# A change to a kernel

A Trainium2 kernel in Tile. Each change is traced through the code before it is run; then its result is given, and at the end why.

## The reference

~~~python
import numpy as np
def setup_inputs():
    B, S, N, D = (16, 4096, 2048, 512)
    return {'x': np.random.randn(B, S, D).astype(np.float32), 'indices': np.sort(np.stack([np.random.choice(S, N, replace=False) for _ in range(B)]), axis=1).astype(np.int64), 'w': np.random.randn(D, D).astype(np.float32)}
def reference(x, indices, w):
    B, S, D = x.shape
    N = indices.shape[1]
    b_idx = np.arange(B)[:, None]
    gathered = x[b_idx, indices, :].copy()
    cs = np.cumsum(gathered, axis=1)
    return np.matmul(cs, w).astype(np.float32)
import numpy as _np_drawn
_drawn = setup_inputs
def setup_inputs():
    _np_drawn.random.seed(137565180)
    return _drawn()
~~~

## The kernel

This version passes the check below.

~~~python
from contextlib import ExitStack
import concourse.bass as bass
import concourse.tile as tile
from concourse import bass_utils, mybir
from concourse._compat import with_exitstack
P = 128
FP32 = mybir.dt.float32
FP16 = mybir.dt.float16
U32 = mybir.dt.uint32
class Lane:
    def __init__(self, eng):
        self.eng = eng
        self.seen = {}
    def need(self, sem, value):
        if value > 0 and self.seen.get(sem.num, 0) < value:
            self.eng.wait_ge(sem, value)
            self.seen[sem.num] = value
@with_exitstack
def kernel_body(
    ctx: ExitStack,
    tc: tile.TileContext,
    x: bass.AP,
    indices: bass.AP,
    w: bass.AP,
    out: bass.AP,
):
    nc = tc.nc
    B, S, D = x.shape
    N = indices.shape[1]
    R = 2
    Q = P // R
    DC = D // P
    NT = N // P
    T = B * NT
    G = T // R
    GB = NT // R
    KI = T // P
    FIRST = 2 * R
    NG = 16
    NH = 4
    NA = 4
    NB = 2
    NC = 4
    NO = 8
    LOOP = 4
    AH = 2
    assert D == 512 and N % (R * P) == 0 and T % P == 0
    x_flat = x.rearrange("b s d -> (b s) d")
    const = ctx.enter_context(tc.tile_pool(name="const", bufs=1))
    ps = ctx.enter_context(tc.tile_pool(name="ps", bufs=1, space=bass.MemoryType.PSUM))
    idx_first = const.tile([P, FIRST, 2], U32)
    idx64 = const.tile([P, KI, 2 * P], U32)
    idxf = const.tile([P, KI, P], FP32)
    idxg = const.tile([P, KI, P], U32)
    w32 = const.tile([P, DC, D], FP32)
    w16 = const.tile([P, DC, D], FP16)
    ut = const.tile([P, R, Q], FP16)
    ident = const.tile([P, P], FP32)
    zeros = const.tile([P, D], FP16)
    spare = const.tile([P, 1], FP16)
    g32 = [const.tile([P, R, D], FP32, name=f"g32_{i}") for i in range(NG // R)]
    g16 = [const.tile([P, R, D], FP16, name=f"g16_{i}") for i in range(NH)]
    cst = [const.tile([P, DC, R, P], FP16, name=f"cst{i}") for i in range(NC)]
    ob = [const.tile([P, R, D], FP32, name=f"ob{i}") for i in range(NO)]
    pa = [ps.tile([P, DC, R, Q], FP32, name=f"pa{i}") for i in range(NA)]
    pb = [ps.tile([P, R, D], FP32, name=f"pb{i}") for i in range(NB)]
    ctx.enter_context(tc.tile_critical(no_gpsimd_drain=True))
    def sem(name):
        return tc.alloc_semaphore(name)
    s_z, s_ut, s_wc, s_if, s_pt, s_prep, s_c0, s_c1 = (
        sem(f"s_{n}") for n in ("z", "ut", "wc", "if", "pt", "prep", "c0", "c1")
    )
    s_first = [sem(f"s_first{k}") for k in range(2)]
    s_w = [sem(f"s_w{c}") for c in range(DC)]
    s_idx = [sem(f"s_idx{k}") for k in range(KI)]
    s_el = [sem(f"s_el{j}") for j in range(R)]
    s_ol = [sem(f"s_ol{j}") for j in range(R)]
    s_g = [sem(f"s_g{i}") for i in range(NG)]
    s_o = [sem(f"s_o{i}") for i in range(NO)]
    s_c = sem("s_c")
    s_a = sem("s_a")
    s_d = sem("s_d")
    s_b = sem("s_b")
    s_e = sem("s_e")
    pool, pe, dve, act, sp = (
        Lane(e) for e in (nc.gpsimd, nc.tensor, nc.vector, nc.scalar, nc.sync)
    )
    def gather(t):
        g, r = divmod(t, R)
        if g >= NG // R:
            pool.need(s_c0, R)
            pool.need(s_c, g - NG // R)
        if t < FIRST:
            pool.need(s_first[g], 16)
            ap = idx_first[:, t, 0:1]
        else:
            pool.need(s_prep, t // P + 1)
            ap = idxg[:, t // P, t % P : t % P + 1]
        nc.gpsimd.indirect_dma_start(
            out=g32[g % (NG // R)][:, r, :],
            out_offset=None,
            in_=x_flat,
            in_offset=bass.IndirectOffsetOnAxis(ap=ap, axis=0),
            element_offset=(t // NT) * S * D,
        ).then_inc(s_g[t % NG], 16)
    def cast(g):
        for t in range(R * g, R * g + R):
            act.need(s_g[t % NG], 16 * (t // NG + 1))
        act.need(s_a, R * (g - NH + 1))
        nc.scalar.copy(out=g16[g % NH][:], in_=g32[g % (NG // R)][:]).then_inc(s_c, 1)
    def cast_tile(t, done):
        g, r = divmod(t, R)
        act.need(s_g[t % NG], 16 * (t // NG + 1))
        act.need(s_a, R * (g - NH + 1))
        nc.scalar.copy(out=g16[g % NH][:, r], in_=g32[g % (NG // R)][:, r]).then_inc(done, 1)
    def sums(t, first=0):
        g, r = divmod(t, R)
        if isinstance(first, int):
            if g in (0, G - 1):
                pe.need(s_c1 if g else s_c0, r + 1)
            else:
                pe.need(s_c, g)
            pe.need(s_ut, 4)
            pe.need(s_d, t - NA + 1)
        elif r == 0:
            nc.tensor.wait_ge(s_c, first + g)
        for c in range(DC):
            mm = nc.tensor.matmul(
                out=pa[t % NA][:, c],
                lhsT=g16[g % NH][:, r, c * P : (c + 1) * P],
                rhs=ut[:],
                start=(c == 0),
                stop=(c == DC - 1),
            )
        mm.then_inc(s_a, 1)
    def carry(t):
        g, r = divmod(t, R)
        dve.need(s_b, R * (g - NC + 1))
        dve.need(s_a, t + 1)
        dst = cst[g % NC][:, :, :, r * Q : (r + 1) * Q]
        if t % NT == 0:
            nc.vector.tensor_copy(out=dst, in_=pa[t % NA][:]).then_inc(s_d, 1)
            return
        e = (r - 1) % R
        last = cst[(t - 1) // R % NC][:, :, R - 1, e * Q + Q - 1 : e * Q + Q]
        dve.need(s_d, t)
        nc.vector.tensor_tensor(
            out=dst,
            in0=pa[t % NA][:],
            in1=last.unsqueeze(2).broadcast_to([P, DC, R, Q]),
            op=mybir.AluOpType.add,
        ).then_inc(s_d, 1)
    def project(g, j, first=0):
        if isinstance(first, int):
            pe.need(s_wc, DC)
            pe.need(s_d, R * (g + 1))
            pe.need(s_e, g - NB + 1)
        elif j == 0:
            nc.tensor.wait_ge(s_d, R * first + R * (g + 1))
            nc.tensor.wait_ge(s_e, first + (g - NB + 1))
        for c in range(DC):
            mm = nc.tensor.matmul(
                out=pb[g % NB][:, j],
                lhsT=cst[g % NC][:, c, j, :],
                rhs=w16[:, c, :],
                start=(c == 0),
                stop=(c == DC - 1),
            )
        mm.then_inc(s_b, 1)
    def drain(g):
        act.need(s_o[g % NO], 16 * (g // NO))
        act.need(s_b, R * (g + 1))
        nc.scalar.copy(out=ob[g % NO][:], in_=pb[g % NB][:]).then_inc(s_e, 1)
    def store(g):
        b, h = divmod(g, GB)
        dst = out[b, h * R * P : (h + 1) * R * P, :].rearrange("(p j) d -> p j d", j=R)
        sp.need(s_e, g + 1)
        nc.sync.dma_start(out=dst, in_=ob[g % NO][:]).then_inc(s_o[g % NO], 16)
    def drain_last(j, lane, copy):
        g = G - 1
        lane.need(s_o[g % NO], 16 * (g // NO))
        lane.need(s_b, R * g + j + 1)
        copy(out=ob[g % NO][:, j], in_=pb[g % NB][:, j]).then_inc(s_el[j], 1)
    def store_last():
        b, h = divmod(G - 1, GB)
        dst = out[b, h * R * P : (h + 1) * R * P, :].rearrange("(p j) d -> p j d", j=R)
        for j in range(R):
            sp.need(s_el[j], 1)
            nc.sync.dma_start(out=dst[:, j], in_=ob[(G - 1) % NO][:, j]).then_inc(s_ol[j], 16)
    with nc.allow_non_contiguous_dma(reason="a few indices, one per partition"):
        for k, eng in enumerate((nc.sync, nc.scalar)):
            t = k * R
            eng.dma_start(
                out=idx_first[:, t : t + R, :],
                in_=indices[0, t * P : (t + R) * P]
                .bitcast(U32)
                .rearrange("(t p w) -> p t w", p=P, w=2),
            ).then_inc(s_first[k], 16)
    idx_rows = indices.bitcast(U32).rearrange("b (t q) -> (b t) q", q=2 * P)
    for k in range(KI):
        nc.sync.dma_start(
            out=idx64[:, k, :], in_=idx_rows[k * P : (k + 1) * P, :]
        ).then_inc(s_idx[k], 16)
    for c in range(DC):
        nc.sync.dma_start(out=w32[:, c, :], in_=w[c * P : (c + 1) * P, :]).then_inc(s_w[c], 16)
    for g in range(G - 1):
        store(g)
    store_last()
    for g in range(G - NO, G - 1):
        sp.need(s_o[g % NO], 16 * (g // NO + 1))
    for j in range(R):
        sp.need(s_ol[j], 16)
    nc.gpsimd.memset(ident[:], 1.0).then_inc(s_ut, 1)
    nc.gpsimd.memset(ut[:], 1.0).then_inc(s_ut, 1)
    pool.need(s_ut, 2)
    nc.gpsimd.affine_select(
        out=ident[:],
        in_=ident[:],
        compare_op=mybir.AluOpType.is_equal,
        fill=0.0,
        base=0,
        pattern=[[-1, P]],
        channel_multiplier=1,
    ).then_inc(s_ut, 1)
    nc.gpsimd.affine_select(
        out=ut[:],
        in_=ut[:],
        compare_op=mybir.AluOpType.is_ge,
        fill=0.0,
        base=0,
        pattern=[[1, R], [R, Q]],
        channel_multiplier=-1,
    ).then_inc(s_ut, 1)
    for t in range(T):
        gather(t)
    nc.gpsimd.drain()
    def busy(n):
        pe.need(s_z, 1)
        for _ in range(n):
            nc.tensor.matmul(
                out=pb[NB - 1][:, R - 1], lhsT=zeros[:, :P], rhs=zeros[:], start=True, stop=True
            )
    nc.vector.memset(zeros[:], 0.0).then_inc(s_z, 1)
    for k in range(KI):
        dve.need(s_idx[k], 16)
        nc.vector.tensor_copy(out=idxf[:, k, :], in_=idx64[:, k, 0::2]).then_inc(s_if, 1)
    busy(9)
    for k in range(KI):
        pe.need(s_ut, 3)
        pe.need(s_if, k + 1)
        nc.tensor.transpose(
            out=pb[k % NB][:, 0, :P], in_=idxf[:, k, :], identity=ident[:]
        ).then_inc(s_pt, 1)
    busy(10)
    for k in range(KI):
        dve.need(s_pt, k + 1)
        nc.vector.tensor_copy(out=idxg[:, k, :], in_=pb[k % NB][:, 0, :P]).then_inc(s_prep, 1)
    for c in range(DC // 2, DC):
        dve.need(s_w[c], 16)
        nc.vector.tensor_copy(out=w16[:, c, :], in_=w32[:, c, :]).then_inc(s_wc, 1)
    for t in range(T):
        carry(t)
    drain_last(0, dve, nc.vector.tensor_copy)
    def step(g, first=0):
        for j in range(R):
            project(g, j, first)
            if not isinstance(first, int) or g + AH < G:
                sums(R * (g + AH) + j, first)
    for t in range(R):
        sums(t)
    pe.need(s_prep, KI)
    for j in range(R):
        project(0, j)
        sums(R + j)
    for t in range(2 * R, R * (AH + 1)):
        sums(t)
    for g in range(1, LOOP):
        step(g)
    with nc.tensor.Fori(LOOP, G - LOOP, LOOP) as first:
        for g in range(LOOP):
            step(g, first)
    for g in range(G - LOOP, G - AH - 1):
        step(g)
    project(G - 3, 0)
    project(G - 3, 1)
    sums(T - 2)
    project(G - 2, 0)
    sums(T - 1)
    project(G - 2, 1)
    project(G - 1, 0)
    project(G - 1, 1)
    act.need(s_z, 1)
    nc.scalar.copy(out=spare[:], in_=zeros[:, :1])
    for c in range(DC // 2):
        act.need(s_w[c], 16)
        nc.scalar.copy(out=w16[:, c, :], in_=w32[:, c, :]).then_inc(s_wc, 1)
    for t in range(R):
        cast_tile(t, s_c0)
    for g in range(1, AH + 1):
        cast(g)
    for g in range(G - 1):
        if g + AH + 1 < G - 1:
            cast(g + AH + 1)
        elif g + AH + 1 == G - 1:
            for t in range(T - R, T):
                cast_tile(t, s_c1)
        drain(g)
    drain_last(1, act, nc.scalar.copy)
_INS = ['x', 'indices', 'w']
_OUTS = [((16, 2048, 512), 'float32')]
def kernel(**inputs):
    import numpy as _np
    import concourse.bacc as _bacc
    import concourse.tile as _tile
    from concourse import mybir as _mybir
    from concourse.bass_utils import run_bass_kernel_spmd as _run
    nc = _bacc.Bacc("TRN2", target_bir_lowering=False, num_devices=1)
    arrays, args = {}, []
    for name in _INS:
        a = _np.ascontiguousarray(inputs[name])
        if a.dtype.kind in "iu":
            a = a.astype(_np.int64)
        arrays[f"in_{name}_dram"] = a
        args.append(nc.dram_tensor(f"in_{name}_dram", a.shape, _mybir.dt.from_np(a.dtype), kind="ExternalInput").ap())
    for i, (shape, dtype) in enumerate(_OUTS):
        dt = _mybir.dt.from_np(_np.dtype(dtype))
        args.append(nc.dram_tensor(f"out_{i}_dram", shape, dt, kind="ExternalOutput").ap())
    with _tile.TileContext(nc) as tc:
        kernel_body(tc, *args)
    r = _run(nc, [arrays], core_ids=[0])
    got = tuple(r.results[0][f"out_{i}_dram"] for i in range(len(_OUTS)))
    return got[0]
~~~

## The check

Each version is built for the chip and then run in the instruction-level simulator with its race detector on. The run must end, and the outputs must be finite and agree with the reference within bounds. A version can fail by a data race, a semaphore race, a deadlock, NaN or inf, wrong values, a read of memory that it has not written, or a refusal by the build. The simulator fills memory that was never written with NaN and refuses most reads of bytes that still belong to an earlier tile. Tile gives a tile its slot at its first write; tiles of one tag take their slots in the order in which the code first writes them, while other ready work may be reordered; a deadlock over slots is found when the kernel is built. The race detector takes semaphore waits and drains, with what follows from them, as order. Queue order serves between TensorE's matmuls and transposes, except in the row-tile case below; on another engine it does not order a compute instruction's write after an earlier compute instruction's read, whatever the distance. It also counts as data races, when nothing orders them, two engines on one PSUM bank and 32-partition quadrant, reads included; two matmuls from different row tiles of one tiling mode into one bank and quadrant; and two Pool instructions in which different Q7 cores both read or both write the same 16 partitions, the cores being counted from each operand's start partition. A wait on an engine's compute instruction covers its earlier compute instructions. Most reads of SBUF or PSUM bytes last written under another tensor's name are refused, padding included.

## Change 1, to the kernel above

~~~diff
--- before.py
+++ after.py
@@ -38,13 +38,12 @@
     FIRST = 2 * R
     NG = 16
     NH = 4
-    NA = 4
+    NA = 2
     NB = 2
     NC = 4
     NO = 8
-    LOOP = 4
     AH = 2
-    assert D == 512 and N % (R * P) == 0 and T % P == 0
+    assert R == 2 and D == 512 and N % (R * P) == 0 and T % P == 0
     x_flat = x.rearrange("b s d -> (b s) d")
     const = ctx.enter_context(tc.tile_pool(name="const", bufs=1))
     ps = ctx.enter_context(tc.tile_pool(name="ps", bufs=1, space=bass.MemoryType.PSUM))
@@ -54,7 +53,7 @@
     idxg = const.tile([P, KI, P], U32)
     w32 = const.tile([P, DC, D], FP32)
     w16 = const.tile([P, DC, D], FP16)
-    ut = const.tile([P, R, Q], FP16)
+    ut = const.tile([P, R, P], FP16)
     ident = const.tile([P, P], FP32)
     zeros = const.tile([P, D], FP16)
     spare = const.tile([P, 1], FP16)
@@ -62,7 +61,7 @@
     g16 = [const.tile([P, R, D], FP16, name=f"g16_{i}") for i in range(NH)]
     cst = [const.tile([P, DC, R, P], FP16, name=f"cst{i}") for i in range(NC)]
     ob = [const.tile([P, R, D], FP32, name=f"ob{i}") for i in range(NO)]
-    pa = [ps.tile([P, DC, R, Q], FP32, name=f"pa{i}") for i in range(NA)]
+    pa = [ps.tile([P, DC, R, P], FP32, name=f"pa{i}") for i in range(NA)]
     pb = [ps.tile([P, R, D], FP32, name=f"pb{i}") for i in range(NB)]
     ctx.enter_context(tc.tile_critical(no_gpsimd_drain=True))
     def sem(name):
@@ -106,58 +105,44 @@
     def cast(g):
         for t in range(R * g, R * g + R):
             act.need(s_g[t % NG], 16 * (t // NG + 1))
-        act.need(s_a, R * (g - NH + 1))
         nc.scalar.copy(out=g16[g % NH][:], in_=g32[g % (NG // R)][:]).then_inc(s_c, 1)
     def cast_tile(t, done):
         g, r = divmod(t, R)
         act.need(s_g[t % NG], 16 * (t // NG + 1))
-        act.need(s_a, R * (g - NH + 1))
         nc.scalar.copy(out=g16[g % NH][:, r], in_=g32[g % (NG // R)][:, r]).then_inc(done, 1)
-    def sums(t, first=0):
+    def sums(t):
         g, r = divmod(t, R)
-        if isinstance(first, int):
-            if g in (0, G - 1):
-                pe.need(s_c1 if g else s_c0, r + 1)
-            else:
-                pe.need(s_c, g)
-            pe.need(s_ut, 4)
-            pe.need(s_d, t - NA + 1)
-        elif r == 0:
-            nc.tensor.wait_ge(s_c, first + g)
+        if g in (0, G - 1):
+            pe.need(s_c1 if g else s_c0, r + 1)
+        else:
+            pe.need(s_c, g)
+        pe.need(s_d, g - NA + 1)
         for c in range(DC):
             mm = nc.tensor.matmul(
-                out=pa[t % NA][:, c],
+                out=pa[g % NA][:, c] if r == 0 else pa[g % NA][:, c, :, Q:],
                 lhsT=g16[g % NH][:, r, c * P : (c + 1) * P],
-                rhs=ut[:],
-                start=(c == 0),
-                stop=(c == DC - 1),
+                rhs=ut[:] if r == 0 else ut[:, :, :Q],
+                start=(r == 0 and c * R * P % D == 0),
+                stop=(r == R - 1 and (c + 1) * R * P % D == 0),
             )
-        mm.then_inc(s_a, 1)
-    def carry(t):
-        g, r = divmod(t, R)
-        dve.need(s_b, R * (g - NC + 1))
-        dve.need(s_a, t + 1)
-        dst = cst[g % NC][:, :, :, r * Q : (r + 1) * Q]
-        if t % NT == 0:
-            nc.vector.tensor_copy(out=dst, in_=pa[t % NA][:]).then_inc(s_d, 1)
+        if r == R - 1:
+            mm.then_inc(s_a, 1)
+    def carry(g):
+        dve.need(s_a, g + 1)
+        dst = cst[g % NC]
+        if g % GB == 0:
+            nc.vector.tensor_copy(out=dst[:], in_=pa[g % NA][:]).then_inc(s_d, 1)
             return
-        e = (r - 1) % R
-        last = cst[(t - 1) // R % NC][:, :, R - 1, e * Q + Q - 1 : e * Q + Q]
-        dve.need(s_d, t)
+        last = cst[(g - 1) % NC][:, :, R - 1, P - 1 : P]
+        dve.need(s_d, g)
         nc.vector.tensor_tensor(
-            out=dst,
-            in0=pa[t % NA][:],
-            in1=last.unsqueeze(2).broadcast_to([P, DC, R, Q]),
+            out=dst[:],
+            in0=pa[g % NA][:],
+            in1=last.unsqueeze(2).broadcast_to([P, DC, R, P]),
             op=mybir.AluOpType.add,
         ).then_inc(s_d, 1)
-    def project(g, j, first=0):
-        if isinstance(first, int):
-            pe.need(s_wc, DC)
-            pe.need(s_d, R * (g + 1))
-            pe.need(s_e, g - NB + 1)
-        elif j == 0:
-            nc.tensor.wait_ge(s_d, R * first + R * (g + 1))
-            nc.tensor.wait_ge(s_e, first + (g - NB + 1))
+    def project(g, j):
+        pe.need(s_d, min(g + 1 + j, G) if g else 1)
         for c in range(DC):
             mm = nc.tensor.matmul(
                 out=pb[g % NB][:, j],
@@ -166,10 +151,10 @@
                 start=(c == 0),
                 stop=(c == DC - 1),
             )
-        mm.then_inc(s_b, 1)
+        if j == R - 1 or g == G - 1:
+            mm.then_inc(s_b, 1)
     def drain(g):
-        act.need(s_o[g % NO], 16 * (g // NO))
-        act.need(s_b, R * (g + 1))
+        act.need(s_b, g + 1)
         nc.scalar.copy(out=ob[g % NO][:], in_=pb[g % NB][:]).then_inc(s_e, 1)
     def store(g):
         b, h = divmod(g, GB)
@@ -179,7 +164,7 @@
     def drain_last(j, lane, copy):
         g = G - 1
         lane.need(s_o[g % NO], 16 * (g // NO))
-        lane.need(s_b, R * g + j + 1)
+        lane.need(s_b, g + j + 1)
         copy(out=ob[g % NO][:, j], in_=pb[g % NB][:, j]).then_inc(s_el[j], 1)
     def store_last():
         b, h = divmod(G - 1, GB)
@@ -228,7 +213,7 @@
         compare_op=mybir.AluOpType.is_ge,
         fill=0.0,
         base=0,
-        pattern=[[1, R], [R, Q]],
+        pattern=[[1, R], [R, P]],
         channel_multiplier=-1,
     ).then_inc(s_ut, 1)
     for t in range(T):
@@ -251,42 +236,38 @@
         nc.tensor.transpose(
             out=pb[k % NB][:, 0, :P], in_=idxf[:, k, :], identity=ident[:]
         ).then_inc(s_pt, 1)
-    busy(10)
+    busy(5)
     for k in range(KI):
         dve.need(s_pt, k + 1)
         nc.vector.tensor_copy(out=idxg[:, k, :], in_=pb[k % NB][:, 0, :P]).then_inc(s_prep, 1)
     for c in range(DC // 2, DC):
         dve.need(s_w[c], 16)
         nc.vector.tensor_copy(out=w16[:, c, :], in_=w32[:, c, :]).then_inc(s_wc, 1)
-    for t in range(T):
-        carry(t)
+    for g in range(G):
+        carry(g)
     drain_last(0, dve, nc.vector.tensor_copy)
-    def step(g, first=0):
-        for j in range(R):
-            project(g, j, first)
-            if not isinstance(first, int) or g + AH < G:
-                sums(R * (g + AH) + j, first)
+    pe.need(s_ut, 4)
     for t in range(R):
         sums(t)
     pe.need(s_prep, KI)
+    pe.need(s_wc, DC)
     for j in range(R):
         project(0, j)
         sums(R + j)
     for t in range(2 * R, R * (AH + 1)):
         sums(t)
-    for g in range(1, LOOP):
-        step(g)
-    with nc.tensor.Fori(LOOP, G - LOOP, LOOP) as first:
-        for g in range(LOOP):
-            step(g, first)
-    for g in range(G - LOOP, G - AH - 1):
-        step(g)
+    for g in range(1, G - AH - 1):
+        for j in range(R):
+            sums(R * (g + AH) + j)
+            project(g, j)
+    pe.need(s_e, G - 2 - NB)
     project(G - 3, 0)
     project(G - 3, 1)
     sums(T - 2)
     project(G - 2, 0)
     sums(T - 1)
     project(G - 2, 1)
+    pe.need(s_e, G - NB)
     project(G - 1, 0)
     project(G - 1, 1)
     act.need(s_z, 1)
@@ -299,6 +280,7 @@
     for g in range(1, AH + 1):
         cast(g)
     for g in range(G - 1):
+        act.need(s_o[g % NO], 16 * (g // NO))
         if g + AH + 1 < G - 1:
             cast(g + AH + 1)
         elif g + AH + 1 == G - 1:
~~~

### Trace

1. Hunks in order, with G=128, T=256, GB=8, Q=64.
- Constants: NA 4→2, LOOP dropped, R==2 asserted.
- `ut` becomes [P,2,128].
- `pa` becomes [P,4,2,128] FP32, two tiles.
- `cast`, `cast_tile`: the `s_a` wait is removed (g16 reuse).
- `sums`: accumulates both tiles of a group in one `pa`, with new start/stop flags; `s_a` once per group.
- `carry`: once per group; the `s_b` wait is removed (cst reuse).
- `project`: the `s_e` and `s_wc` waits are removed, the `s_d` threshold is new; `s_b` once per group, twice for the last.
- `drain`: the `s_o` wait moves to the ACT loop; `drain_last` gets new `s_b` counts.
- `affine_select` pattern [R,P]; busy(10)→busy(5).
- PE program: the Fori becomes a Python loop with sums before project; `s_e` waits appear at 124 and 126.

2. PSUM space. `pa` is 4*2*128*4 = 4096 bytes, two banks, times two = 4 banks. `pb` is 2*512*4 = 4096 bytes, two banks, times two = 4. The total is 8 of 8 banks, so it fits exactly. SBUF grows by only 256 bytes per partition in `ut`.

3. Values. `ut[k,j,p]` is 1 where j+2p-k >= 0. For r=0 the sum at output row 2p+j takes rows k <= 2p+j, as needed. For r=1 the input rows are 128+k, so k <= 2(p-64)+j. That is `ut[:, :, :Q]` written to `pa[..., Q:]`, both [P,2,64]. The unwritten part, p<64, needs no row of the second tile. The mapping agrees with `"(p j) d -> p j d"`.

4. Does the start flag lose a partial sum? `start=(r == 0 and c * R * P % D == 0)` is true for c=0 and c=2. Those are the first writes to bank 0 and bank 1 of the tile. c=1 and c=3 find clear bits and overwrite. r=1 finds the bits set and adds. This matches the Trainium skill's page on PSUM: `first_mm` clears the whole bank on the quadrants written, and a matmul without it adds or overwrites by the bit. The projects that come between the halves use `pb` banks. Closed.

5. `pa` reuse: sums of group g waits `s_d >= g-1`, which is carry(g-2), the last reader of pa[g%2]. For g=2 it is 1, for g=127 it is 126. Carry(g) waits `s_a >= g+1`, raised by the last matmul of r=1. Closed.

6. g16 reuse without `s_a`: cast(g+3) follows drain(g-1) on ACT, and that waited `s_b >= g`, the last matmul of project(g-1,1). Sums of group g-1 are earlier on PE, and matmuls complete in program order. cast(4) follows drain(0), which is behind sums(0) and sums(1). cast_tile(254) follows drain(123), which is behind the sums of group 123. Closed.

7. cst reuse without `s_b`: carry(g) overwrites cst[g%4], read by project(g-4) and, for `last`, by carry(g-3). Its `s_a >= g+1` is raised by sums(2g+1), issued in the loop trip g-2, after project(g-4,1). For g=4 that is sums(9) in trip 2, after project(0,1). The DVE read is covered by `dve.need(s_d, g)`. At g=8 that line is skipped, but carry(7) already waited for `s_d` 7, which covers carry(5). Closed.

8. Deadlock over `s_d`: project(g,1) waits g+2, carry(g+1), which needs sums of group g+1, issued one trip before. At g=126, j=1, it waits min(128,128)=128, carry(127), and sums(255) is issued before. Project(0,·) waits 1. No cycle.

9. `s_b` counts: groups 0..126 give 127, then project(127,0) gives 128 and project(127,1) gives 129. `g + j + 1` is 128 and 129. The two `drain_last` copies read different banks of pb[1], so DVE may read bank j=0 while PE writes j=1. Closed.

10. `pb` reuse in the loop. Project(g) overwrites pb[g%2], which drain(g-2) reads, and now no `s_e` wait stands there. Which line orders it? Before project(g,0) stands `sums(R * (g + AH) + j)` with `pe.need(s_c, g)`, that is `s_c >= g+2`. ACT issues cast(g+2) in its trip g-1, after drain(g-2). The wait on that cast covers the earlier drain. For g=2: s_c >= 4, cast(4) in trip 1, after drain(0). For g=60: cast(62) in trip 59, after drain(58). For g=124: cast(126) in trip 123, after drain(122). Closed for 1..124. For project(0) and project(1), `pe.need(s_prep, KI)` covers the DVE reads of pb.

11. `pb` reuse in the tail. drain(g) brings `s_e` to g+1.
- project(125) overwrites pb[1] and needs drain(123), `s_e >= 124`. `pe.need(s_e, G - 2 - NB)` is 124. Ordered.
- project(126) overwrites pb[0] and needs drain(124), `s_e >= 125`. The next `s_e` wait is `pe.need(s_e, G - NB)` = 126, but it comes after `project(G - 2, 1)`.
- project(127) needs drain(125), `s_e >= 126`. Ordered.

12. Can project(126,0) be ordered behind drain(124) by another chain? `sums(T - 2)` waits `s_c1 >= 1`. ACT trip 124 has g+AH+1 = 127 = G-1, so it issues cast_tile(254), cast_tile(255) and only then drain(124). The wait covers drain(123), not drain(124). `project(G - 2, 0)` waits `s_d >= 127`, carry(126), already waited for by project(125,1). The carries wait only for `s_a` and `s_d`, and `s_a` comes from PE itself. `sums(T - 1)` waits `s_c1 >= 2`, again before drain(124), and project(126,1) adds only `s_d` 128, from carry(127). The gathers behind the last cast tiles depend on `s_c` up to 119. No chain reaches drain(124).

13. Consequence. Drain(124) reads both banks of pb[0] over all partitions, while project(126,0) and project(126,1) write them. The PE matmuls of project(125) and sums(254) may give the copy time to finish, but neither is a wait on ACT. This is an unordered write after read, and also an ACT–PE pair on one PSUM bank and quadrant, which the Trainium skill's PSUM page says must be guarded by semaphore.

14. Remaining places: `act.need(s_o[g % NO], 16 * (g // NO))` precedes drain(g) in the same trip, so ob reuse stays ordered. At g=8 it asks for 16, store(0), which needs only drain(0). `s_wc` 4 and `s_ut` 4 are waited for before first use. Carry's operands are in legal memories, with one PSUM input.

15. Weighing: the arithmetic, space and semaphore counts hold. The one fault is the missing `s_e >= 125` before project(126), unordered on every schedule even if the accesses are far apart in time. The forecast is a data race on pb[0] between drain(124) and project(126).

Verdict before the run: it fails with a data race (chance of passing: 6 in 100).

### Result

The version failed with a data race.

~~~text
PsumBankConflict: PSUM bank conflict (core 0): PE WRITE(pb0_97) and the earlier Activation READ(pb0_97) both use PSUM bank 4, partitions 0-31, and nothing orders them: the earlier instruction is Activation instruction #259 and engine PE is only synchronized with Activation instructions through #257.
Prior Instruction I-4747 : ACT TensorCopy wait:S[s_b]>=125 out=[dt.float32@ob4_91_set:[[1024, 128], [1, 1024]]] in=[dt.float32@pb0_97_set:[[1024, 128], [1, 1024]]]  update:S[s_e]++1
Current Instruction I-3966 :  PE Matmult out=[dt.float32@pb0_97_set:[[1024, 128], [1, 512]]] in=[dt.float16@w16_66_set:[[2048, 128], [1, 512]], dt.float16@cst2_85_set:[[1024, 128], [1, 128]]] start_tensor_calc=True stop_tensor_calc=False tile_size=(128, 128) tile_position=(0, 0) 
~~~

## Trying a fix

Steps 11 and 12 found it. Activation instruction #259, with `S[s_b]>=125`, is drain(124) reading `pb0_97`; I-3966 is a matmul of project(126, 0). PE knows ACT only through #257, which fits the wait on cast_tile(254). The missing wait is `s_e >= 125`.

~~~diff
--- before.py
+++ after.py
@@ -265,4 +265,5 @@
     project(G - 3, 1)
     sums(T - 2)
+    pe.need(s_e, G - 1 - NB)
     project(G - 2, 0)
     sums(T - 1)
~~~

G - 1 - NB is 125, the count that drain(124) raises, so both halves of project(126) come after that read. No cycle appears: drain(124) needs only project(124, 1), issued earlier, and cast tiles whose gathers need `s_c` up to 119. The later wait for 126 still guards project(127). A second fault could still hide in the last few instructions, where the counts 128 and 129 of `s_b` hold. Chance of passing: 95 in 100.

The patched version passed the check.

The run confirms the missing order in the simulator; the patched version was not run on a chip. The patch cures the fault. It gives up the overlap of project(126), and of `sums(T - 1)` queued behind it, with drain(124). The forecast's "drain(124) needs only project(124, 1)" and cast tiles is too narrow: `act.need(s_o[g % NO], 16 * (g // NO))` also asks for 240, through store(116), which closes no cycle.

## Why change 1 failed

The deciding rule is the stated check's: two engines on one PSUM bank and quadrant must be ordered. Before the change, `pe.need(s_e, g - NB + 1)` in `project` gave that order for every unrolled group. The Trainium skill's page "PSUM — Partial Sum Buffer" makes it a chip hazard too: overlap raises `PSUM_COLLISION` and mostly gives the reader wrong data, and an early write replaces group 124's results.

The trace in hindsight. Steps 11 and 12 decided it. The message names the pair that they name, in bank 4, which fits step 2's count of four banks for `pa` before `pb`. Step 10's closure of the loop through `s_c >= g+2` recounts correctly, and the patched version adds no wait there and passes, which supports it. The pass also supports the closures of steps 4 to 9 under the check.

To carry over. When per-iteration waits are replaced by a few hoisted ones in a peeled tail, compute for each buffer reuse the count it needs, and check that a wait of at least that count, or another chain of waits that implies it, stands before the write. An indirect chain that covers the loop, here through the casts, may be ordered differently around the drain in the last trips.
